# A change to a kernel

A Trainium2 kernel in raw Bass. Each change is traced through the code before it is run; then its result is given, and at the end why.

## The inputs

From the reference program:

~~~python
D_MODEL = 1024
BATCH = 1
SEQ = 256
DEPTH = 1
GLA_HEADS = 4
GLA_DK = 64
GLA_DV = 128
GLA_LOWRANK = 16
GLA_TAU = 16.0
GLA_CHUNK = 64
MOBA_HEADS = 8
MOBA_DH = 64
MOBA_BLOCK = 256
MOBA_TOPK = 3
MOBA_QCHUNK = 128
REL_BUCKETS = 32
REL_MAX_DIST = 128
MEM_LEN = 256
MEM_HEADS = 4
MEM_DH = 128
N_GROUPS = 4
EXPERTS_PER_GROUP = 8
N_EXPERTS = N_GROUPS * EXPERTS_PER_GROUP
TOPK_IN_GROUP = 2
D_EXPERT = 512
MOE_BLOCK = 128
EPS = 1e-6
GLA_QK = GLA_HEADS * GLA_DK
GLA_V = GLA_HEADS * GLA_DV
MOBA_W = MOBA_HEADS * MOBA_DH
MEM_W = MEM_HEADS * MEM_DH
IN_SPLITS = (GLA_QK, GLA_QK, GLA_V, GLA_V, GLA_LOWRANK, MOBA_W, MOBA_W, MOBA_W, D_MODEL, D_MODEL)
D_IN = sum(IN_SPLITS)
SPLIT_POINTS = tuple(sum(IN_SPLITS[:i + 1]) for i in range(len(IN_SPLITS) - 1))
DEPTH_2 = 2
DIFF_HEADS = 4
DIFF_HEAD_DIM = 64
DIFF_WIDTH = DIFF_HEADS * 2 * DIFF_HEAD_DIM
SB_HEADS = 8
SB_HEAD_DIM = 64
SB_WIDTH = SB_HEADS * SB_HEAD_DIM
IN_COLS = 3 * DIFF_WIDTH + 3 * SB_WIDTH + 2 * D_MODEL
def setup_inputs(seed=0):
    out = dict(first_inputs(seed))
    for name, value in second_inputs(seed + 1).items():
        if name != "x":
            out[name + "_2"] = value
    return out
def setup_inputs(seed=0):
    import zlib
    import numpy as np
    out = dict(_drawn_inputs(seed))
    spreads = {}
    factors = {'g_mem': 4.167,
     'g_cross': 3.888,
     'b_gate_2': 8.0,
     'diff_subln_2': 4.814,
     'norm_ffn_2': 3.074,
     'norm_final_2': 8.043,
     'g_moe': 3.242,
     'b_router_group': 8.0,
     'b_router_expert': 3.523}
    for name, (base, spread) in spreads.items():
        noise = np.random.default_rng([zlib.crc32(name.encode()), seed]).standard_normal(out[name].shape)
        drawn = base * np.exp(spread * noise) if base else spread * noise
        out[name] = __import__('jax').numpy.asarray(drawn.astype(out[name].dtype))
    for name, factor in factors.items():
        out[name] = (out[name] * factor).astype(out[name].dtype)
    return out
~~~

## The kernel

This version passes the check below. Parts that the changes do not touch are left out, as marked.

~~~python
import math
from contextlib import ExitStack
import concourse.bass as bass
import numpy as np
from concourse import mybir
F32 = mybir.dt.float32
F32R = mybir.dt.float32r
BF16 = mybir.dt.bfloat16
I32 = mybir.dt.int32
U32 = mybir.dt.uint32
ALU = mybir.AluOpType
ACT = mybir.ActivationFunctionType
AX = mybir.AxisListType.X
P = 128
T = 256
TB = T // P
D = 1024
KT = D // P
EPS = 1e-6
BIG = 1.0e30
HALF = 512
NE = 32
PAIRS = NE // 2
SLOTS = 32
# ... lines 25 to 28 left out
RING = 6
# ... lines 30 to 44 left out
NROWS = _n
# ... lines 46 to 49 left out
        at, n = table[name]
# ... lines 51 to 124 left out
    plan, use = {}, [0] * 8
    bank = 0
# ... lines 127 to 129 left out
        bank = (bank + 1) % 8
    for i, name in enumerate(["n_moe", "route"] + [f"ht{i}" for i in range(4)] + ["rank"]):
        at = (i + 1) % 4
# ... lines 133 to 138 left out
    bank = 0
# ... lines 140 to 142 left out
        bank = (bank + 1) % 8
# ... lines 144 to 156 left out
CHUNK = {}
LAST_GROUP = {}
for _i, (_name, _g) in enumerate(FIRST_CHUNKS):
    CHUNK[_name] = (_i % RAW, _i // RAW)
# ... lines 161 to 165 left out
ALL_CHUNKS = list(CHUNK)
SPLIT = list(ALL_CHUNKS)
# ... lines 168 to 170 left out
def build(nc, a, out):
    with ExitStack() as ctx:
        def sb(name, shape, dt=F32):
            return ctx.enter_context(nc.sbuf_tensor(name, shape, dt))
        def sem(name):
            return ctx.enter_context(nc.semaphore(name))
        tail_hn = sb("tail_hn", [P, 4096])
        tail, hn = tail_hn[:, 0:2048], tail_hn[:, 2048:4096].rearrange("p (k n) -> p k n", k=KT)
        xres = sb("xres", [P, KT, T])
# ... lines 180 to 182 left out
        SQ = sb("SQ", [P, 2048])
        TMP = sb("TMP", [P, 1536])
        sm = sb("sm", [P, 96])
        cnt = sb("cnt", [P, 1], I32)
        with ExitStack() as over:
            hx, G, SZ, KV, ring = (over.enter_context(nc.sbuf_tensor(n, [P, w], F32)) for n, w in (
# ... lines 189 to 193 left out
            ring = ring[:, :].rearrange("p (s n) -> p s n", s=RING)
# ... lines 195 to 198 left out
        parts = sb("parts", [P, 4, 4096], F32R)
        ps = [ctx.enter_context(nc.psum_tensor(f"bank{i}", [P, HALF], F32)) for i in range(8)]
# ... lines 201 to 212 left out
        ident, later, earlier, ones, m64, iota = (const(ca, CA, n) for n in CA)
        rope, cosT, sinT, causal, strict = (const(cb, CB, n) for n in CB)
        eps_col, eps2_col = sm[:, 0:1], sm[:, 92:93]
        both_gains, both_weight = gcol[:, NROWS:NROWS + 8], sm[:, 76:84]
        def gain(name, k):
            at, n = ROWS[name]
            return gcol[:, at + k:at + k + 1]
# ... lines 220 to 230 left out
        z_parts = (view(SKr, 2048, KT, T), view(SKr, 0, KT, T))
# ... lines 232 to 234 left out
        ffn_root, final_root = SQ[:, 1024:1280], SQ[:, 0:256]
# ... lines 236 to 270 left out
        selT, gsil, hidT = KV[:, 384:640], view(KV, 640, 4, 2 * SLOTS), view(KV, 896, 4, 2 * SLOTS)
# ... lines 272 to 277 left out
        zero, ones_b, later_b = (TMP[:, at:at + n].bitcast(BF16) for at, n in ((1104, 68), (1172, 64), (1236, 64)))
# ... lines 279 to 284 left out
        lam_s, lam_e, lam, subs = sm[:, 64:68], sm[:, 68:72], sm[:, 72:74], sm[:, 74:75]
        dq, dk, dv = view(G, 0, 4, T), view(G, 1024, 4, T), view(G, 2048, TB, HALF)
        bq, bk, bv = view(G, 3072, 4, T), view(G, 4096, 4, T), view(G, 5120, TB, HALF)
        od = dq
# ... lines 289 to 293 left out
        y_out = view(G, 0, TB, D)
# ... lines 295 to 299 left out
        bank_full = [sem(f"bank_full{i}") for i in range(8)]
        bank_free = [sem(f"bank_free{i}") for i in range(8)]
        slot_landed = [sem(f"slot_landed{i}") for i in range(RAW)]
        store_landed = [sem(f"store_landed{i}") for i in range(5)]
        over_landed = [sem(f"over_landed{i}") for i in range(3)]
        tail_landed, const_in, rows_in, mem_in, x_in, bias_in, small_in, router_in, cb_in, lam_in = (
            sem(n) for n in ("tail_landed", "const_in", "rows_in", "mem_in", "x_in", "bias_in", "small_in",
                             "router_in", "cb_in", "lam_in"))
        urow_masked, urow_stored, hankel_in = sem("urow_masked"), sem("urow_stored"), sem("hankel_in")
        high_made, low_made, down_used = sem("high_parts_made"), sem("low_parts_made"), sem("down_chunk_used")
        hn_high, hn_split, z_high, z_split = sem("hn_high"), sem("hn_split"), sem("z_high"), sem("z_split")
        hid_high, hid_split = sem("hid_high"), sem("hid_split")
        first_high, first_split, second_high = sem("first_out_high"), sem("first_out_split"), sem("second_out_high")
        hid_silu, hid_scaled = sem("hid_silu"), sem("hid_scaled")
        last_landed = [sem(f"last_down_landed{i}") for i in range(2)]
        first_landed, weight_ready, weight_root = sem("first_half_landed"), sem("weight_ready"), sem("weight_root")
        xg_ready, xg_high, xg_split = sem("x_by_gain"), sem("x_by_gain_high"), sem("x_by_gain_split")
        dve_chain, act_chain = sem("dve_chain"), sem("act_chain")
        eps_ready, sq_ready, h_ready = sem("eps_ready"), sem("sq_ready"), sem("h_ready")
        gla_softplus, gla_diffs, gla_exps, gla_scaled = (sem(n) for n in ("gla_softplus", "gla_diffs", "gla_exps", "gla_scaled"))
        hsq_ready, og_ready, merged_ready = sem("hsq_ready"), sem("og_ready"), sem("merged_ready")
        logit_ready, exp_ready, prob_ready = sem("logit_ready"), sem("exp_ready"), sem("prob_ready")
        z_sig, rotated = sem("z_sigmoid"), sem("rotated")
# ... lines 323 to 329 stand in the diff
        sum_made, mean_made, last_root = sem("sum_made"), sem("mean_made"), sem("last_root_made")
        y_gained, y_first, y_second = sem("y_gained"), sem("y_first_half"), sem("y_second_half")
        sq_summed, tok_root_ready, masks_made = sem("sq_summed"), sem("tok_root_ready"), sem("masks_made")
        blank, passed, iota_moved = sem("blank"), sem("passed"), sem("iota_moved")
        sb_logs, sb_rem, sb_exp, sb_prob = (sem(n) for n in ("sb_logs", "sb_rem", "sb_exp", "sb_prob"))
        lam_sums, lam_exps, out_done = sem("lam_sums"), sem("lam_exps"), sem("out_done")
        moe_sems = []
        for tag in ("", "over_"):
            moe_sems.append({n: sem(tag + n) for n in (
                "used", "gather_done", "guT_done", "selT_done",
                "gu_a", "gu_d", "silu_made", "sel_made", "selw_made", "xe_out", "hidT_out", "selT_out", "y_out")})
        def b(name):
            return ps[PLAN[name][0]]
        def full(eng, name):
            eng.wait_ge(bank_full[PLAN[name][0]], PLAN[name][1] + 1)
# ... lines 345 to 347 left out
        def fin(ins, name):
            ins.then_inc(bank_full[PLAN[name][0]], 1)
        def emptied(eng, name):
            eng.wait_ge(bank_free[PLAN[name][0]], PLAN[name][1] + 1)
# ... lines 352 to 358 left out
        def landed(eng, name):
            slot, use = CHUNK[name]
            short = sum(16 for n in ("ckv_k", "dq.0") if slot == CHUNK[n][0] and use >= CHUNK[n][1])
            eng.wait_ge(slot_landed[slot], 32 * (use + 1) - short)
        block = ctx.enter_context(nc.Block())
        @block.sync
        def _(sp):
# ... lines 366 to 380 left out
            def released(name):
                i = ALL_CHUNKS.index(name)
                before = ALL_CHUNKS[i - RAW] if i >= RAW else None
                if before in SPLIT:
                    sp.wait_ge(low_made, 2 * SPLIT.index(before) + 2)
# ... lines 386 to 414 left out
            def fill(pair, part_of, store, landed_sem, late_sem=None, slots=(0, 1)):
                for j in slots:
# ... lines 417 to 419 left out
                    if late_sem is None:
# ... lines 421 to 423 left out
                if late_sem is not None:
# ... lines 425 to 432 left out
            sp.wait_ge(low_made, 2 * SPLIT.index("cq") + 2)
# ... lines 434 to 437 left out
            sp.wait_ge(low_made, 2 * SPLIT.index("co") + 2)
# ... lines 439 to 462 left out
            for l in range(LAYERS):
                off2 = dict(dq=0, dk=512, dv=1024, sq=1536, sk=2048, sv=2560, ga0=3072, ga1=3584, gb0=4096, gb1=4608)
                for i, (name, _) in enumerate(LAYER_CHUNKS):
# ... lines 466 to 484 left out
                    if l + 1 == LAYERS and name == "ffn4":
                        sp.wait_ge(hn_split, 4 * SPLIT_NORMS.index("n_ffn" + f".{l}") + 4)
# ... lines 487 to 490 left out
            for tb in range(TB):
                sp.wait_ge(y_first, tb + 1)
                sp.wait_ge(y_second, tb + 1)
                sp.dma_start(out[0, tb * P:(tb + 1) * P, :], y_out[:, tb, :]).then_inc(out_done, 16)
# ... lines 495 to 507 left out
        def _(pe):
            mm, tr = nc.tensor.matmul, nc.tensor.transpose
            def linear_f(chunk, src, names, h_at, first=0):
                landed(pe, chunk)
                w = wide[CHUNK[chunk][0]]
                for j, name in enumerate(names):
                    room(pe, name)
                    for half in range(2):
                        mt = 2 * (first + j) + half
                        for k in range(KT):
                            if mt == 0:
                                pe.wait_ge(h_ready, h_at + k + 1)
                            m = mm(b(name)[:, T * half:T * half + T], w[:, k, P * mt:P * mt + P], src[:, k, :],
                                   start=k == 0, stop=k == KT - 1)
                    fin(m, name)
            PASSES = ((0, 1), (0, 0), (1, 0))
            def ready(chunk, k, nk=8):
                if k % (nk // 2) == 0:
                    pe.wait_ge(low_made, 2 * SPLIT.index(chunk) + k // (nk // 2) + 1)
            def split_tile(chunk, src, name, mt):
                half = mt % 2
                if half == 0:
                    room(pe, name)
                for k in range(KT):
                    ready(chunk, k)
                    for i, (ws, xs) in enumerate(PASSES):
                        m = mm(b(name)[:, T * half:T * half + T], part(chunk, ws)[:, k, P * mt:P * mt + P], src[xs][:, k, :],
                               start=k == 0 and i == 0, stop=k == KT - 1 and i == 2)
                if half:
                    fin(m, name)
            def split_by_turns(chunk, src, names, fresh):
# ... lines 539 to 560 stand in the diff
                    if j == 0 and fresh:
                        split_by_turns(chunk, src, [name], fresh)
                    else:
                        split_tile(chunk, src, name, 2 * j)
                        split_tile(chunk, src, name, 2 * j + 1)
            def hn_fresh(name):
                return hn_split, 4 * SPLIT_NORMS.index(name)
            def group_f(chunk, name, j):
                split_tile(chunk, hn_parts, name, 2 * j)
                split_tile(chunk, hn_parts, name, 2 * j + 1)
            def split_t(chunk, names, src=hn_parts, between=None):
                for tb, name in enumerate(names):
# ... lines 573 to 575 left out
                    for k in range(KT):
                        ready(chunk, k)
                        for i, (xs, ws) in enumerate(PASSES):
                            m = mm(b(name)[:, :], src[xs][:, k, P * tb:P * tb + P], part(chunk, ws)[:, k, :],
                                   start=k == 0 and i == 0, stop=k == KT - 1 and i == 2)
                    fin(m, name)
            def norm_sum(name):
                room(pe, name)
                if name in ADDED:
                    pe.wait_ge(sq_added, 3 * ADDED.index(name) + 3)
                for k in range(2 if name in ADDED else KT):
                    if name not in ADDED and k % 2 == 0:
                        pe.wait_ge(sq_ready, 4 * NORMS.index(name) + k // 2 + 1)
# ... lines 589 to 740 left out
            def merge_out(sfx, chunks, second, n):
                for chunk, src, names in ((chunks[0] + sfx, first_parts, "pa"), (chunks[1] + sfx, second_parts, "pb")):
                    for j in range(4):
                        name = f"{names}{j}{sfx}"
                        room(pe, name)
                        for half in range(2):
                            mt = 2 * j + half
# ... lines 748 to 797 left out
            def route_logits(ks):
                for k in ks:
                    pe.wait_ge(h_ready, 8 * NORMS.index("n_moe") + k + 1)
# ... lines 801 to 813 left out
            for j in range(4):
                name = f"cw{j}"
                room(pe, name)
                for ks in (range(3), (3,)):
                    for half in range(2):
                        for k in ks:
# ... lines 820 to 822 left out
                            for i, (ws, xs) in enumerate(PASSES):
                                m = mm(b(name)[:, T * half:T * half + T], part("co", ws)[:, k, P * (2 * j + half):P * (2 * j + half) + P],
                                       oc_parts[xs][:, k, :], start=half == 0 and k == 0 and i == 0, stop=half == 1 and k == 3 and i == 2,
                                       skip_group_check=True)
# ... lines 827 to 832 left out
            pe.wait_ge(sq_ready, 4 * NORMS.index("n_moe") + 4)
# ... lines 834 to 840 left out
            def start_from_residual(tiles):
                for ft in tiles:
                    mm(ps[4 + ft // 2][:, T * (ft % 2):T * (ft % 2) + T], ident, xres[:, ft, :], start=ft % 2 == 0, stop=False,
                       skip_group_check=True)
# ... lines 845 to 865 left out
            def combine():
                for c in range(4):
                    for half in range(2):
                        r, ft = 64 * half, 4 * half + c
# ... lines 870 to 877 left out
            def pair(s, n, g, store_of, landed_of, first=False, last=False):
                pe.wait_ge(s["xe_out"], g + 1)
                for e in range(2):
# ... lines 881 to 889 left out
                    if e == 0:
                        if not first:
                            pe.wait_ge(s["y_out"], n + 1)
# ... lines 893 to 907 left out
                for kk in range(4):
                    if last and kk % 2 == 0:
                        pe.wait_ge(last_landed[kk // 2], 32)
                    for c in range(4):
                        half, e = c // 2, c % 2
                        at = D * kk + HALF * half
                        m = mm(ps[3][SLOTS * c:SLOTS * (c + 1), :], hidT[:, kk, SLOTS * e:SLOTS * (e + 1)],
# ... lines 915 to 918 left out
            def main_pair(p):
                pair(s, p, p, lambda j: (3 * p + j) % STORES,
                     lambda j: pe.wait_ge(store_landed[(3 * p + j) % STORES], 32 * ((3 * p + j) // STORES + 1)),
                     p == 0, p == PAIRS - 1)
            def last_pair():
                main_pair(PAIRS - 1)
                pe.wait_ge(s["y_out"], PAIRS + 1)
                combine().then_inc(passed, 1)
            for p in range(PAIRS - 1):
                main_pair(p)
            pe.wait_ge(count_ready, 1)
            most = pe.value_load(cnt[0:1, 0:1], min_val=0, max_val=T)
            with pe.If(most > SLOTS):
                last_pair()
                o = moe_sems[1]
                with pe.Fori(0, OVER_PASSES) as q:
                    pe.wait_ge(blank, q + 2)
                    gather(o, q * (PAIRS + 1))
                    with pe.Fori(0, PAIRS) as p:
                        n = q * PAIRS + p
                        pair(o, n, q * (PAIRS + 1) + p, lambda j: j, lambda j: pe.wait_ge(over_landed[j], n * 32 + 32))
# ... lines 940 to 966 stand in the diff
                pe.wait_ge(hn_split, 4 * SPLIT_NORMS.index("n_attn" + x) + 4)
                split_t("dv" + x, ["dv0" + x, "dv1" + x])
                def diff_scores(h):
                    for i in range(2):
                        causal_scores(f"{('ds', 'de')[i]}{h}{x}", dq, dk, 2 * h + i)
                def diff_turn(h):
                    pe.wait_ge(prob_ready, 12 + 4 * l + h + 1)
                    causal_turn(f"dt{h}{x}", p1[h % 2])
                def diff_out(h):
# ... lines 976 to 981 left out
                if l == 0:
                    norm_sum("n_final")
# ... lines 984 to 1093 left out
        def _(act):
            A = nc.scalar.activation
            chain = [0]
            def link(ins):
                chain[0] += 1
                ins.then_inc(act_chain, 1)
                act.wait_ge(act_chain, chain[0])
# ... lines 1101 to 1113 left out
            def norm_squares(name, src, made=None, beside=None):
                for j in range(4):
                    if made:
                        emptied(act, made[j])
                    A(two(view(SQ, 0, KT, T), j), two(src, j), ACT.Square).then_inc(sq_ready, 1)
                    if beside:
                        beside(j)
            def norm_root(name):
                full(act, name)
                if NORMS.index(name) and name != "n_final":
                    act.wait_ge(h_ready, 8 * NORMS.index(name))
# ... lines 1125 to 1131 left out
            def high(chunk, halves=(0, 1)):
# ... lines 1133 to 1136 left out
                for i in halves:
                    A(parts[:, 2 * (r % 2), 2048 * i:2048 * i + 2048], ring[:, CHUNK[chunk][0], 2048 * i:2048 * i + 2048],
                      ACT.Copy).then_inc(high_made, 1)
            def hn_highs(name, tiles=range(4)):
                for j in tiles:
                    act.wait_ge(h_ready, 8 * NORMS.index(name) + 2 * j + 2)
                    A(two(hn_parts[0], j), two(hn, j), ACT.Copy).then_inc(hn_high, 1)
            def z_highs(n):
                for j in range(4):
                    act.wait_ge(merged_ready, 4 * n + j + 1)
                    A(two(z_parts[0], j), two(z1, j), ACT.Copy).then_inc(z_high, 1)
# ... lines 1148 to 1150 left out
            for j in range(4):
# ... lines 1152 to 1155 left out
                A(SQ[:, 512 * j:512 * j + 512], b(f"mt{j}")[:, :], ACT.Square).then_inc(mem_high, 1)
            landed(act, "ckv_k")
            A(parts[:, 0, 2048:4096], ring[:, CHUNK["ckv_k"][0], 2048:4096], ACT.Copy).then_inc(high_made, 2)
# ... lines 1159 to 1186 left out
            for i, (src, scale) in enumerate(((dmid, 1), (dmid, -1), (dlast, -1), (bcum, 1))):
                A(ex[i], src, ACT.Exp, scale=scale / 16.0).then_inc(gla_exps, 1)
# ... lines 1189 to 1201 left out
            def first_highs(n, o):
                act.wait_ge(og_ready, n + 1)
                for i in range(2):
                    A(two(first_parts[0], i), two(o, i), ACT.Copy).then_inc(first_high, 1)
            def second_highs(name, i):
                full(act, name)
                A(second_parts[0][:, i, :], b(name)[:, 0:T], ACT.Copy).then_inc(second_high, 1)
# ... lines 1209 to 1247 left out
            def cross_beside(j):
                act.wait_ge(h_ready, 8 * NORMS.index("n_cross") + 2 * j + 2)
                A(two(hn_parts[0], j), two(hn, j), ACT.Copy).then_inc(cross_high, 1)
                if j == 1:
                    high("cq")
            def take_oc(h):
                full(act, f"co{h}")
                A(oc_parts[0][:, h, :], b(f"co{h}")[:, 0:T], ACT.Copy).then_inc(oc_high, 1)
# ... lines 1256 to 1258 left out
            def cross_exp(h):
# ... lines 1260 to 1262 left out
                for tb in range(TB):
                    last = A(cprob[h][:, tb, :], b(f"cs{h}")[:, T * tb:T * tb + T], ACT.Exp, bias=nm(i, tb),
                             scale=P ** -0.5, accum_out=sums(i, tb))
# ... lines 1266 to 1285 left out
            def take_gather(s, g):
                act.wait_ge(s["gather_done"], g + 1)
                A(xe, ps[2][:, :].rearrange("p (a b) -> p a b", b=2 * SLOTS), ACT.Copy).then_inc(s["xe_out"], 1)
            def act_pair(s, n, g, last=False):
                act.wait_ge(s["used"], n * 3 + 1)
                A(gu[0].rearrange("s (k p) -> s p k", k=4), ps[0][:, :].rearrange("s (p k) -> s p k", k=4),
                  ACT.Copy).then_inc(s["gu_a"], 1)
# ... lines 1293 to 1295 left out
                A(gsil, ps[1][:, :].rearrange("p (k u s) -> p k u s", k=4, u=2)[:, :, 0, :], ACT.Silu).then_inc(s["silu_made"], 1)
                act.wait_ge(s["used"], n * 3 + 3)
                A(y, ps[3][:, :], ACT.Copy).then_inc(s["y_out"], 1)
            s = moe_sems[0]
            take_gather(s, 0)
            for p in range(PAIRS):
                if p == PAIRS - 1:
                    act.wait_ge(count_ready, 1)
                    most = act.value_load(cnt[0:1, 0:1], min_val=0, max_val=T)
                act_pair(s, p, p, p == PAIRS - 1)
            with act.If(most > SLOTS):
                o = moe_sems[1]
                with act.Fori(0, OVER_PASSES) as q:
                    take_gather(o, q * (PAIRS + 1))
# ... lines 1310 to 1325 stand in the diff
                last.then_inc(sq_ready, 1)
            high("dk.0")
            for l in range(LAYERS):
                x = f".{l}"
                def xg_highs(j):
                    act.wait_ge(xg_ready, 8 * (l - 1) + 2 * j + 2)
                    A(two(z_parts[0], j), two(hn, j), ACT.Copy).then_inc(xg_high, 1)
                if l:
                    norm_squares("n_attn" + x, xres, [f"fo{j}.{l - 1}" for j in range(4)], xg_highs)
                    high("dk" + x)
                norm_root("n_attn" + x)
                high("dv" + x)
                hn_highs("n_attn" + x)
                if l == 0:
                    for j in range(4):
                        emptied(act, f"acc{j}")
                    norm_squares("n_final", xres)
                    act.wait_ge(lam_sums, 1)
                    A(lam_e, lam_s, ACT.Exp).then_inc(lam_exps, 1)
                emptied(act, "dk1" + x)
                high("sq" + x)
# ... lines 1347 to 1435 left out
                for j in range(11):
# ... lines 1437 to 1439 left out
                    A(two(hid_parts[0], j), hid_raw[j % 3], ACT.Copy).then_inc(hid_high, 1)
# ... lines 1441 to 1450 left out
            A(tail_parts[0], tail_w, ACT.Copy).then_inc(tail_high, 1)
# ... lines 1452 to 1456 left out
            def last_sqrt(tb):
                act.wait_ge(sum_made, 2 * tb + 2)
                act.wait_ge(mean_made, tb + 1)
                A(tok_root[:, tb:tb + 1], sq_sum[:, 2 * tb + 1:2 * tb + 2], ACT.Sqrt, bias=sq_mean[:, tb:tb + 1],
                  scale=1.0 / D).then_inc(last_root, 1)
            def last_first_half(tb):
                act.wait_ge(tok_root_ready, 2 + tb)
                act.wait_ge(y_gained, tb + 1)
                A(y_out[:, tb, 0:HALF], y_out[:, tb, 0:HALF], ACT.Copy, scale=tok_root[:, tb:tb + 1]).then_inc(y_first, 1)
# ... lines 1466 to 1474 left out
        def _(dve):
            v = nc.vector
            chain = [0]
            def link(ins):
                chain[0] += 1
                ins.then_inc(dve_chain, 1)
                dve.wait_ge(dve_chain, chain[0])
# ... lines 1482 to 1495 left out
            def norm_apply(name, src, dst, row, at=0):
                emptied(dve, name)
                link(v.reciprocal(root, root))
                for k in range(KT):
                    v.scalar_tensor_tensor(dst[:, k, :], src[:, k, :], gain(row, at + k), root, ALU.mult, ALU.mult).then_inc(h_ready, 1)
# ... lines 1501 to 1504 left out
            def hn_low(name, j):
                dve.wait_ge(hn_high, 4 * SPLIT_NORMS.index(name) + j + 1)
                v.tensor_tensor(two(hn_parts[1], j), two(hn, j), two(hn_parts[0], j).bitcast(F32), ALU.subtract).then_inc(hn_split, 1)
            def add_squares(name, j):
                if name == "n_mem":
                    dve.wait_ge(mem_high, j + 1)
                else:
                    dve.wait_ge(sq_ready, 4 * NORMS.index(name) + j + 1)
                if j > 1:
                    dve.wait_ge(sq_added, 3 * ADDED.index(name) + j - 1)
                v.tensor_tensor(SQ[:, 0:512], SQ[:, 512 * j:512 * j + 512], SQ[:, 0:512], ALU.add).then_inc(sq_added, 1)
            def gain_apply(row, at, j, ready=h_ready):
                for k in (2 * j, 2 * j + 1):
                    v.tensor_scalar(hn[:, k, :], xres[:, k, :], gain(row, at + k), None, ALU.mult).then_inc(ready, 1)
            def over_tiles(t):
                return t.rearrange("p (a c) -> p a c", a=1).to_broadcast([P, 2, T])
            def low(chunk, halves=(0, 1), beside=False):
                r = SPLIT.index(chunk)
                for i in halves:
                    if not beside:
                        dve.wait_ge(high_made, 2 * r + i + 1)
                    at = slice(2048 * i, 2048 * i + 2048)
                    v.tensor_tensor(parts[:, 2 * (r % 2) + 1, at], ring[:, CHUNK[chunk][0], at],
                                    parts[:, 2 * (r % 2), at].bitcast(F32), ALU.subtract).then_inc(low_made, 1)
# ... lines 1529 to 1538 left out
            v.tensor_tensor(both_gains, gains_of("g_final"), first_attn, ALU.mult)
            v.tensor_tensor(both_weight, gains_of("g_final"), gains_of("g_final"), ALU.mult).then_inc(weight_ready, 1)
            def mem_low(j):
                dve.wait_ge(mem_high, j + 1)
                for half in range(2):
                    k = 2 * j + half
                    last = v.scalar_tensor_tensor(mem_parts[1][:, k, :], b(f"mt{j}")[:, T * half:T * half + T], gain("g_mem", k),
                                                  mem_parts[0][:, k, :].bitcast(F32), ALU.mult, ALU.subtract)
                freed(last, f"mt{j}")
            def first_weights(at):
                link(v.tensor_copy(parts[:, 0, at:at + 1024], ring[:, CHUNK["ckv_k"][0], at:at + 1024]))
                return v.tensor_tensor(parts[:, 1, at:at + 1024], ring[:, CHUNK["ckv_k"][0], at:at + 1024],
# ... lines 1551 to 1557 stand in the diff
            low("ckv_k", [1])
            mem_low(3)
            full(dve, "bucket")
            dve.wait_ge(urow_masked, 1)
            freed(v.tensor_copy(urow[:, 0:T], b("bucket")[0:8, 0:T]), "bucket")
            for j in range(1, 4):
                add_squares("n_mem", j)
            low("ckv_v")
            for j in range(4):
                take(f"xt{j}", two(xres, j))
            emptied(dve, "n_mem")
            v.reciprocal(mem_root, mem_root).then_inc(mem_root_ready, 1)
# ... lines 1570 to 1574 left out
            low("qk", [0])
# ... lines 1576 to 1579 left out
            norm_apply("n_mix", xres, hn, "g_mix")
            low("qk", [1])
            low("v")
# ... lines 1583 to 1602 left out
            v.tensor_tensor(chunks(dlast), chunks(bcum), chunks(bcum)[:, :, 63:64].to_broadcast([P, 8, 64]), ALU.subtract).then_inc(gla_diffs, 1)
# ... lines 1604 to 1677 left out
            def head_apply(o, names, h, col):
                emptied(dve, names[h // 2])
                link(v.reciprocal(hroot[:, h, :], hroot[:, h, :]))
                return v.scalar_tensor_tensor(o[:, h, :], o[:, h, :], col, hroot[:, h, :], ALU.mult, ALU.mult)
            def first_lows(n, o):
                for i in range(2):
                    dve.wait_ge(first_high, 2 * n + i + 1)
                    v.tensor_tensor(two(first_parts[1], i), two(o, i), two(first_parts[0], i).bitcast(F32), ALU.subtract).then_inc(first_split, 1)
            def second_lows(name, n, i):
                dve.wait_ge(second_high, 4 * n + i + 1)
                freed(v.tensor_tensor(second_parts[1][:, i, :], b(name)[:, 0:T], second_parts[0][:, i, :].bitcast(F32), ALU.subtract), name)
# ... lines 1689 to 1693 left out
            for h in range(2, 8):
# ... lines 1695 to 1700 left out
                if h < 6:
                    last = head_apply(og, ["gn0", "gn1"], h - 2, gain("g_gla_head", h - 2))
                if h == 5:
                    link(last)
                    emptied(dve, "r0")
                    emptied(dve, "r1")
                    v.tensor_tensor(og, og, rg, ALU.mult).then_inc(og_ready, 1)
                if h < 6:
                    low("zm0" if h < 4 else "zm1", [h % 2])
            low("proj_gla")
# ... lines 1711 to 1717 stand in the diff
                v.tensor_tensor(two(z_parts[1], j), two(z1, j), two(z_parts[0], j).bitcast(F32), ALU.subtract).then_inc(z_split, 1)
            def cross_low(j):
                dve.wait_ge(cross_high, j + 1)
                v.tensor_tensor(two(hn_parts[1], j), two(hn, j), two(hn_parts[0], j).bitcast(F32), ALU.subtract).then_inc(cross_split, 1)
            def merge(x, n):
                for z, names, c in ((z1, "pa", 2 * n + 1), (z2, "pb", 2 * n + 2)):
                    dve.wait_ge(z_sig, c)
                    for j in range(4):
                        name = f"{names}{j}{x}"
                        if names == "pb" and j == 0:
                            low("out0" + x, [0])
                        full(dve, name)
                        freed(v.tensor_tensor(two(z, j), src_of(name, two(z, j)), two(z, j), ALU.mult), name)
                        if names == "pa" and j < 2:
                            low(("proj_sb" if x else "proj_moba") + x, [j])
                        if names == "pb":
                            emptied(dve, name)
                            v.tensor_tensor(two(z1, j), two(z1, j), two(z2, j), ALU.add).then_inc(merged_ready, 1)
                            if j == 0:
                                low("out0" + x, [1])
# ... lines 1738 to 1800 left out
            v.memset(selT, 0.0).then_inc(blank, 1)
# ... lines 1802 to 1806 left out
            for j in range(4):
# ... lines 1808 to 1810 left out
                if j in (1, 2):
                    dve.wait_ge(sq_ready, 4 * NORMS.index("n_moe") + j + 1)
# ... lines 1813 to 1817 left out
            v.memset(y, 0.0).then_inc(moe_sems[0]["y_out"], 1)
# ... lines 1819 to 1821 left out
            v.reciprocal(tok_root, tok_root).then_inc(tok_root_ready, 1)
# ... lines 1823 to 1839 left out
            v.tensor_tensor(d4, lg4, bc(gm, 4), ALU.subtract).then_inc(route_diff, 1)
# ... lines 1841 to 1851 left out
            v.tensor_tensor(dm, m2, m1, ALU.subtract).then_inc(route_diff, 1)
# ... lines 1853 to 1864 left out
            def dve_pair(s, n, g, p, last=False):
# ... lines 1866 to 1875 left out
                v.tensor_copy(selT, ps[3][:, 0:T]).then_inc(s["selT_out"], 1)
                dve.wait_ge(s["used"], n * 3 + 2)
                v.tensor_copy(gu[1].rearrange("s (k p) -> s p k", k=4),
                              ps[0][:, :].rearrange("s (p k) -> s p k", k=4)).then_inc(s["gu_d"], 1)
# ... lines 1880 to 1892 left out
            link(v.reciprocal(w1, pg))
# ... lines 1894 to 1898 left out
            for p in range(PAIRS):
                dve_pair(s, p, p, p, p == PAIRS - 1)
            most = dve.value_load(cnt[0:1, 0:1], min_val=0, max_val=T)
            with dve.If(most > SLOTS):
                o = moe_sems[1]
                v.memset(sm[:, 1:2], 0.0).then_inc(o["y_out"], 1)
                with dve.Fori(0, OVER_PASSES) as q:
                    dve.wait_ge(passed, q + 1)
                    v.memset(selT, 0.0).then_inc(blank, 1)
                    v.tensor_scalar(iota, iota, float(SLOTS), None, ALU.add).then_inc(iota_moved, 1)
                    dve.wait_ge(iota_moved, q + 1)
# ... lines 1910 to 1926 stand in the diff
                if j:
                    add_squares("n_attn.0", j)
            low("dk.0")
            dve.wait_ge(lam_in, 16)
            lp = lamt.rearrange("p (a b) c -> p a b c", b=2)
            link(v.tensor_tensor(lamt[:, 0:8:2, :], lamt[:, 0:8:2, :], lamt[:, 1:8:2, :], ALU.mult))
            v.reduce_sum(lam_s, lamt[:, 0:8:2, :], AX).then_inc(lam_sums, 1)
            for l in range(LAYERS):
                x = f".{l}"
                lam_init = 0.8 - 0.6 * math.exp(-0.3 * l)
                name = "n_attn" + x
                if l:
# ... lines 1939 to 1947 left out
                    low("dk" + x)
                emptied(dve, name)
                link(v.reciprocal(root, root))
                take_scaled("dq0" + x, two(dq, 0), over_tiles(root))
                take_scaled("dq1" + x, two(dq, 1), over_tiles(root))
                for j in range(4):
                    if l:
                        v.tensor_tensor(two(hn, j), two(hn, j), over_tiles(root), ALU.mult).then_inc(h_ready, 2)
                    else:
                        for k in (2 * j, 2 * j + 1):
                            v.scalar_tensor_tensor(hn[:, k, :], xres[:, k, :], both_gains[:, k:k + 1], root,
                                                   ALU.mult, ALU.mult).then_inc(h_ready, 1)
# ... lines 1960 to 1962 left out
                take_scaled("dk0" + x, two(dk, 0), over_tiles(root))
                take_scaled("dk1" + x, two(dk, 1), over_tiles(root))
# ... lines 1965 to 1992 left out
                def diff_norm(h):
# ... lines 1994 to 2000 left out
                    for j, (at, to) in enumerate(((0, P), (P, 384))):
                        last = v.scalar_tensor_tensor(p1[h % 2][:, at:to], p1[h % 2][:, at:to], recs(i, j), p2[h % 2][:, at:to],
                                                      ALU.mult, ALU.subtract)
                    last.then_inc(prob_ready, 1)
                def take_do(h):
                    full(dve, f"do{h}{x}")
                    freed(v.tensor_copy(od[:, h, :], b(f"do{h}{x}")[:, 0:T]), f"do{h}{x}")
                def diagonals(t):
                    return t.rearrange("p (a c) -> p a c", c=P)[:, 0:3:2, :]
                def sb_logs_of(h):
                    name = f"bz{h}{x}"
                    dve.wait_ge(sb_logs, 8 * l + h + 1)
                    lb, lr = lbeta[h % 2], lrem[h % 2]
                    link(v.scalar_tensor_tensor(lb, lb, -1.0, stick[h % 4], ALU.mult, ALU.subtract))
                    freed(v.scalar_tensor_tensor(lr, b(name)[:, 0:384], -(64 ** -0.5), lb, ALU.mult, ALU.add), name)
                    emptied(dve, name)
                    v.tensor_tensor(diagonals(lr), diagonals(lr), diagonals(strict), ALU.mult).then_inc(sb_rem, 1)
                def sb_add(h):
                    name = f"ba{h}{x}"
                    full(dve, name)
                    freed(v.tensor_tensor(lbeta[h % 2], b(name)[:, 0:384], lbeta[h % 2], ALU.add), name)
# ... lines 2022 to 2042 stand in the diff
                take("sv1" + x, bv[:, 1, :])
# ... lines 2044 to 2049 stand in the diff
                low("ga1" + x, [0])
                sb_logs_of(1)
                sb_add(0)
                sb_mask(0)
                low("ga1" + x, [1])
                take_do(3)
                emptied(dve, "do3" + x)
                head_squares(od)
                for h in range(8):
                    if h < 7:
                        sb_add(h + 1)
# ... lines 2061 to 2073 stand in the diff
                        low("gb1" + x, [h - 2])
                    if h >= 6:
                        low("proj_diff" + x, [h - 6])
                first_lows(l + 1, od)
                second_lows("bo3" + x, l + 1, 3)
                merge(x, l + 1)
                hn_low("n_ffn" + x, 3)
                add_squares("n_ffn" + x, 3)
                low("ffn1" + x)
                emptied(dve, "n_ffn" + x)
                link(v.reciprocal(ffn_root, ffn_root))
                by_root = over_tiles(ffn_root)
                for j in range(11):
# ... lines 2087 to 2092 left out
                    v.tensor_tensor(two(hid_parts[1], j), hid_raw[j % 3], two(hid_parts[0], j).bitcast(F32), ALU.subtract).then_inc(hid_split, 1)
                    low(SPLIT[SPLIT.index(f"ffn{j}{x}") + 2])
                for c in range(5 if l + 1 < LAYERS else 3):
                    if c < 4:
                        low(SPLIT[SPLIT.index(f"down{c}{x}") + 2])
            dve.wait_ge(tail_high, 1)
            v.tensor_tensor(tail_parts[1], tail_w, tail_parts[0].bitcast(F32), ALU.subtract).then_inc(tail_split, 1)
# ... lines 2100 to 2104 left out
            def last_gain(tb):
                emptied(dve, f"fo{2 * tb}.{LAYERS - 1}")
                v.tensor_tensor(y_out[:, tb, 0:HALF], x_last[:, D * tb:D * tb + HALF], gain_row[:, 0:HALF], ALU.mult).then_inc(y_gained, 1)
# ... lines 2108 to 2110 left out
            def last_root_of(tb):
                dve.wait_ge(last_root, tb + 1)
                v.reciprocal(tok_root[:, tb:tb + 1], tok_root[:, tb:tb + 1]).then_inc(tok_root_ready, 1)
# ... lines 2114 to 2153 left out
~~~

## The check

Each version is built for the chip and then run in the instruction-level simulator with its race detector on. The run must end, and the outputs must be finite and agree with the reference within bounds. A version can fail by a data race, a semaphore race, a deadlock, NaN or inf, wrong values, a read of memory that it has not written, or a refusal by the build. The simulator fills memory that was never written with NaN and refuses most reads of bytes that still belong to an earlier tile.

## Change 1, to the kernel above

~~~diff
--- before.py
+++ after.py
@@ -323,7 +323,8 @@
         route_diff, route_exp, mask_ready, keys_ready, count_ready = (sem(n) for n in (
             "route_diff", "route_exp", "mask_ready", "keys_ready", "count_ready"))
         sq_added = sem("squares_added")
-        first_quarter = sem("first_quarter_split")
+        first_quarter = {"ckv_k": sem("first_quarter_split"), "dq.0": sem("dq_first_quarter_split")}
+        exit_high, exit_split, dq_high = sem("exit_high"), sem("exit_split"), sem("dq_second_quarter_high")
         first_mem_landed, mem_high, mem_root_ready = sem("first_mem_half_landed"), sem("mem_high"), sem("mem_root_ready")
         cross_high, cross_split, oc_high = sem("cross_high"), sem("cross_split"), sem("cross_out_high")
         gain_in, x_turned, tail_high, tail_split = sem("gain_in"), sem("x_turned"), sem("tail_high"), sem("tail_split")
@@ -539,22 +540,27 @@
                 for name in names:
                     room(pe, name)
                 for j in range(4):
-                    if fresh:
+                    if fresh and fresh[0] is exit_split:
+                        pass
+                    elif fresh:
                         pe.wait_ge(fresh[0], fresh[1] + j + 1)
                     else:
                         emptied(pe, f"mt{j}")
-                    for mt in range(2 * len(names)):
+                    for mt, ks in (((mt, (2 * j, 2 * j + 1)) for mt in range(2 * len(names))) if not fresh or fresh[0] is not exit_split else
+                                   ((mt, (k,)) for k in (2 * j, 2 * j + 1) for mt in range(2 * len(names)))):
                         at = T * (mt % 2)
-                        for k in (2 * j, 2 * j + 1):
-                            if chunk == "ckv_k" and k < 2:
-                                pe.wait_ge(first_quarter, 1)
+                        for k in ks:
+                            if fresh and fresh[0] is exit_split:
+                                pe.wait_ge(exit_split, k + 1)
+                            if chunk in first_quarter and k < 2:
+                                pe.wait_ge(first_quarter[chunk], 1)
                             else:
                                 pe.wait_ge(low_made, 2 * SPLIT.index(chunk) + k // 4 + 1)
                             for i, (ws, xs) in enumerate(PASSES):
                                 m = mm(b(names[mt // 2])[:, at:at + T], part(chunk, ws)[:, k, P * mt:P * mt + P], src[xs][:, k, :],
                                        start=mt % 2 == 0 and k == 0 and i == 0, stop=mt % 2 == 1 and k == KT - 1 and i == 2,
                                        skip_group_check=True)
-                        if j == 3 and mt % 2:
+                        if j == 3 and mt % 2 and ks[-1] == KT - 1:
                             fin(m, names[mt // 2])
             def split_f(chunk, src, names, fresh=None):
                 for j, name in enumerate(names):
@@ -940,27 +946,33 @@
                     pe.wait_ge(o["y_out"], q * PAIRS + (PAIRS + 1))
                     combine().then_inc(passed, 1)
                     pe.wait_ge(o["xe_out"], (q + 1) * (PAIRS + 1))
+                for i in range(4):
+                    m = mm(ps[4 + i][:, 0:1], zero[0:P, 0:P], zero[:, P:P + 1], start=False, stop=True, skip_group_check=True)
+                    fin(m, f"acc{i}")
             with pe.Else():
-                last_pair()
-            for i in range(4):
-                m = mm(ps[4 + i][:, 0:1], zero[0:P, 0:P], zero[:, P:P + 1], start=False, stop=True, skip_group_check=True)
-                fin(m, f"acc{i}")
+                main_pair(PAIRS - 1)
+                pe.wait_ge(s["y_out"], PAIRS + 1)
+                for i in range(4):
+                    for ft in (2 * i, 2 * i + 1):
+                        r, c = 64 * (ft // 4), ft % 4
+                        m = mm(ps[4 + i][:, T * (ft % 2):T * (ft % 2) + T], y[r:r + 64, P * c:P * c + P], selT[r:r + 64, :],
+                               start=False, stop=ft % 2 == 1, skip_group_check=True)
+                    fin(m, f"acc{i}")
             for l in range(LAYERS):
                 x = f".{l}"
                 if l:
-                    split_by_turns("dq" + x, z_parts, ["dq0" + x], (xg_split, 4 * l))
+                    split_by_turns("dq" + x, z_parts, ["dq0" + x], (xg_split, 4 * (l - 1)))
                     norm_sum("n_attn" + x)
                     split_tile("dq" + x, z_parts, "dq1" + x, 2)
                     split_tile("dq" + x, z_parts, "dq1" + x, 3)
                 else:
-                    split_by_turns("dq" + x, z_parts, ["dq0" + x, "dq1" + x], (xg_split, 0))
+                    split_by_turns("dq" + x, z_parts, ["dq0" + x, "dq1" + x], (exit_split, 0))
                     norm_sum("n_attn" + x)
                 split_f("dk" + x, z_parts, ["dk0" + x, "dk1" + x])
-                for name in ("dq0", "dq1", "dk0", "dk1"):
-                    emptied(pe, name + x)
                 pe.wait_ge(cb_in, 16)
                 for i, (t, name) in enumerate(((dq, "rq"), (dk, "rk"))):
                     for j in range(2):
+                        emptied(pe, f"d{name[1]}{j}{x}")
                         room(pe, f"{name}{j}{x}")
                         m = mm(b(f"{name}{j}{x}")[:, :], rope, t[:, 2 * j:2 * j + 2, :], start=True, stop=True)
                         fin(m, f"{name}{j}{x}")
@@ -1310,16 +1322,22 @@
                     with act.Fori(0, PAIRS) as p:
                         act_pair(o, q * PAIRS + p, q * (PAIRS + 1) + p)
             act.wait_ge(weight_root, 1)
+            def exit_highs(j):
+                full(act, f"acc{j}")
+                for k in (2 * j, 2 * j + 1):
+                    A(z_parts[0][:, k, :], b(f"acc{j}")[:, T * (k % 2):T * (k % 2) + T], ACT.Copy,
+                      scale=both_gains[:, k:k + 1]).then_inc(exit_high, 1)
+            dq_at, dq_pair = CHUNK["dq.0"][0], 2 * (SPLIT.index("dq.0") % 2)
+            exit_highs(0)
+            act.wait_ge(first_landed, 16)
+            A(parts[:, dq_pair, 1024:2048], ring[:, dq_at, 1024:2048], ACT.Copy).then_inc(dq_high, 1)
+            exit_highs(1)
+            exit_highs(2)
+            landed(act, "dq.0")
+            A(parts[:, dq_pair, 2048:4096], ring[:, dq_at, 2048:4096], ACT.Copy).then_inc(high_made, 2)
+            exit_highs(3)
             for j in range(4):
-                full(act, f"acc{j}")
-                for half in range(2):
-                    last = A(z_parts[0][:, 2 * j + half, :], b(f"acc{j}")[:, T * half:T * half + T], ACT.Copy,
-                             scale=both_gains[:, 2 * j + half:2 * j + half + 1])
-                last.then_inc(xg_high, 1)
-            landed(act, "dq.0")
-            A(parts[:, 2 * (SPLIT.index("dq.0") % 2), 2048:4096], ring[:, CHUNK["dq.0"][0], 2048:4096], ACT.Copy).then_inc(high_made, 2)
-            for j in range(4):
-                act.wait_ge(xg_split, j + 1)
+                act.wait_ge(exit_split, 2 * j + 2)
                 for half in range(2):
                     last = A(SQ[:, T * (2 * j + half):T * (2 * j + half) + T], b(f"acc{j}")[:, T * half:T * half + T], ACT.Square,
                              scale=both_weight[:, 2 * j + half:2 * j + half + 1])
@@ -1551,7 +1569,7 @@
                                        parts[:, 0, at:at + 1024].bitcast(F32), ALU.subtract)
             mem_low(0)
             dve.wait_ge(first_mem_landed, 16)
-            first_weights(0).then_inc(first_quarter, 1)
+            first_weights(0).then_inc(first_quarter["ckv_k"], 1)
             mem_low(1)
             first_weights(1024).then_inc(low_made, 1)
             mem_low(2)
@@ -1711,7 +1729,7 @@
             first_lows(0, og)
             second_lows("mo3", 0, 3)
             def xg_low(l, j):
-                dve.wait_ge(xg_high, 4 * l + j + 1)
+                dve.wait_ge(xg_high, 4 * (l - 1) + j + 1)
                 v.tensor_tensor(two(z_parts[1], j), two(hn, j), two(z_parts[0], j).bitcast(F32), ALU.subtract).then_inc(xg_split, 1)
             def z_low(n, j):
                 dve.wait_ge(z_high, 4 * n + j + 1)
@@ -1910,17 +1928,25 @@
                     select(o, 0)
                     with dve.Fori(0, PAIRS) as p:
                         dve_pair(o, q * PAIRS + p, q * (PAIRS + 1) + p, p)
+            dq_at, dq_pair = CHUNK["dq.0"][0], 2 * (SPLIT.index("dq.0") % 2)
+            def exit_lows(j):
+                for k in (2 * j, 2 * j + 1):
+                    dve.wait_ge(exit_high, 2 * j + 2)
+                    v.scalar_tensor_tensor(z_parts[1][:, k, :], b(f"acc{j}")[:, T * (k % 2):T * (k % 2) + T], both_gains[:, k:k + 1],
+                                           z_parts[0][:, k, :].bitcast(F32), ALU.mult, ALU.subtract).then_inc(exit_split, 1)
+            def dq_low(at, high):
+                return v.tensor_tensor(parts[:, dq_pair + 1, at:at + 1024], ring[:, dq_at, at:at + 1024],
+                                       high.bitcast(F32), ALU.subtract)
             dve.wait_ge(first_landed, 16)
-            link(v.tensor_copy(parts[:, 2 * (SPLIT.index("dq.0") % 2), 0:2048], ring[:, CHUNK["dq.0"][0], 0:2048]))
-            low("dq.0", [0], beside=True)
-            for j in range(4):
-                dve.wait_ge(xg_high, j + 1)
-                for half in range(2):
-                    last = v.scalar_tensor_tensor(z_parts[1][:, 2 * j + half, :], b(f"acc{j}")[:, T * half:T * half + T],
-                                                  both_gains[:, 2 * j + half:2 * j + half + 1],
-                                                  z_parts[0][:, 2 * j + half, :].bitcast(F32), ALU.mult, ALU.subtract)
-                last.then_inc(xg_split, 1)
+            link(v.tensor_copy(parts[:, dq_pair, 0:1024], ring[:, dq_at, 0:1024]))
+            dq_low(0, parts[:, dq_pair, 0:1024]).then_inc(first_quarter["dq.0"], 1)
+            exit_lows(0)
+            dve.wait_ge(dq_high, 1)
+            dq_low(1024, parts[:, dq_pair, 1024:2048]).then_inc(low_made, 1)
+            exit_lows(1)
+            exit_lows(2)
             low("dq.0", [1])
+            exit_lows(3)
             for j in range(4):
                 dve.wait_ge(sq_ready, 4 * NORMS.index("n_attn.0") + j + 1)
                 take(f"acc{j}", two(xres, j))
@@ -2022,21 +2048,23 @@
                 def sb_mask(h):
                     dve.wait_ge(sb_exp, 8 * l + h + 1)
                     v.tensor_tensor(diagonals(stick[h % 4]), diagonals(stick[h % 4]), diagonals(strict), ALU.mult).then_inc(sb_prob, 1)
+                def final_apply(ks):
+                    for k in ks if l == 0 else ():
+                        v.scalar_tensor_tensor(xres[:, k, :], xres[:, k, :], gain("g_final", k), final_root,
+                                               ALU.mult, ALU.mult).then_inc(h_ready, 1)
                 diff_logits(0)
                 diff_norm(0)
                 low("sk" + x)
                 diff_logits(1)
+                if l == 0:
+                    emptied(dve, "n_final")
+                    link(v.reciprocal(final_root, final_root))
                 diff_norm(1)
                 low("sv" + x)
                 take_do(0)
-                if l == 0:
-                    emptied(dve, "n_final")
-                    link(v.reciprocal(final_root, final_root))
-                    for k in range(KT):
-                        v.scalar_tensor_tensor(xres[:, k, :], xres[:, k, :], gain("g_final", k), final_root,
-                                               ALU.mult, ALU.mult).then_inc(h_ready, 1)
                 full(dve, "dt0" + x)
                 diff_logits(2)
+                final_apply(range(4))
                 diff_norm(2)
                 low("ga0" + x)
                 take("sv0" + x, bv[:, 0, :])
@@ -2044,6 +2072,7 @@
                 take_do(1)
                 full(dve, "dt1" + x)
                 diff_logits(3)
+                final_apply(range(4, KT))
                 diff_norm(3)
                 sb_logs_of(0)
                 take_do(2)
@@ -2061,13 +2090,15 @@
                         sb_mask(h + 1)
                     if h in (2, 4, 6):
                         second_lows(f"bo{h // 2 - 1}{x}", l + 1, h // 2 - 1)
+                    if h == 2:
+                        head_apply(od, ["dn0" + x, "dn1" + x], 0, subs)
                     if h in (0, 2, 4):
                         sb_logs_of(h + 2)
                         sb_logs_of(h + 3)
                     if h < 2:
                         low("gb0" + x, [h])
-                    for i in {4: (0,), 5: (1, 2), 6: (3,)}.get(h, ()):
-                        last = head_apply(od, ["dn0" + x, "dn1" + x], i, subs)
+                    if h in (4, 5, 6):
+                        last = head_apply(od, ["dn0" + x, "dn1" + x], h - 3, subs)
                     if h == 6:
                         last.then_inc(og_ready, 1)
                     if h in (2, 3):
~~~

### Trace

1. The hunks, in order.
 - Semaphores: `first_quarter` becomes a dict of two, and `exit_high`, `exit_split`, `dq_high` are added.
 - `split_by_turns`: for `exit_split` the order becomes k outer, mt inner. Waits are per k, and `fin` is gated on `ks[-1] == KT - 1`.
 - PE exit: zero matmuls with `fin` go into `If`. `Else` combines per bank 4..7 with its own `fin`. `xg_split` is rebased to `4 * (l - 1)`, and the rope `emptied` waits move into the loop.
 - ACT: `exit_highs` in four pieces, plus the second quarter of dq.0.
 - DVE: ckv_k uses its dict entry, `xg_high` is rebased, and `exit_lows` and `dq_low` are added.
 - DVE layer loop: `final_apply` split 4+4, the final root's reciprocal moved earlier, and head 0's `head_apply` moved to h == 2.

2. Does the reordered loop start and finish each bank correctly? With names dq0 and dq1, j=0 yields (0,(0,)),(1,(0,)),(2,(0,)),(3,(0,)), then k=1. `start` holds at mt 0 and mt 2 for k=0, i=0. The mt 1 and mt 3 halves then find clear bits and overwrite, as the Trainium skill's page on PSUM describes. At j=1, k=2 and 3 accumulate. At j=3, k=6 gives `ks[-1]` = 6 and no `fin`. k=7 gives `fin` at mt 1 (dq0) and mt 3 (dq1), one each, on the matmul carrying `stop`. In the other form `ks[-1]` is 7 at j=3, so its `fin` count is unchanged.

3. Are the weight waits complete? A chunk row is 8 x 512 columns, so k<2 is columns 0:1024. DVE links the copy of that quarter, and its low part increments `first_quarter["dq.0"]`. k=2,3 wait `low_made` at 2*index+1, raised by `dq_low(1024,...)` after `dve.wait_ge(dq_high, 1)`. k=4..7 wait 2*index+2, raised by `low("dq.0", [1])`, which waits `high_made` 2*index+2. ACT still adds 2 and DVE still adds two increments in total, so later counts hold. The ring slot cannot be reused before ACT's quarter is read, because `dq_high` precedes both `low_made` increments.

4. Can ACT write `parts[:, dq_pair, 1024:2048]` too early? It does so after `exit_highs(0)`, hence after `full(act, "acc0")`, and after `first_landed` 16. The old code let DVE write that quarter with no acc wait, so the new write has a stronger one. Source columns 1024:2048 belong to the half that the old copy 0:2048 took under the same semaphore.

5. Do ACT and DVE meet in an acc bank? ACT reads acc j twice, giving `exit_high` 2j+2. DVE waits exactly 2j+2 before either read. ACT's Square waits `exit_split` 2j+2: 2, 4, 6, 8 for j=0..3, so DVE has left bank j. `take(f"acc{j}"...)` waits `sq_ready`. Each bank is handed over serially, and `exit_lows` takes only one PSUM tensor.

6. A cycle between ACT and DVE? ACT: highs 0, dq quarter, highs 1, highs 2, `high_made`, highs 3. DVE: quarter, lows 0, `dq_high`, lows 1 and 2, `low [1]`, lows 3. Every DVE wait on ACT names an earlier ACT item, and ACT waits on `exit_split` only after all its highs. PE waits on neither before the acc `fin`s. The order has no cycle.

7. PE exit arithmetic. Old combine: r = 64*half, ft = 4*half + c. New: ft=0 gives r=0, c=0; ft=3 gives r=0, c=3; ft=5 gives r=64, c=1; ft=7 gives r=64, c=3. Bank 4+i equals 4+ft//2. Banks 4 and 5 take only rows 0-63 in this group and 6 and 7 only rows 64-127, so two row tiles do not share a bank. `passed` is no longer raised in `Else`. Its printed waiter, `dve.wait_ge(passed, q + 1)`, is inside `If`. Each acc gets one `fin` on either branch.

8. The new overlap: acc0 becomes full while acc1..3 still need `y` and `selT`. During that time ACT writes `z_parts[0][:, 0:2, :]`, and DVE writes `z_parts[1]` and the dq parts. Formerly every acc `fin` followed the whole combine. Does `z_parts`, in `SKr`, overlap `y` or `selT = KV[:, 384:640]`? The lines declaring `SKr` and `y` are left out, so the printed code neither closes nor proves this. SQ is safe even if `y` were there, since the Squares follow `full` of acc3. This is the riskiest place.

9. Rebased xg counts: for l=1, `xg_highs` raises 1..4, `xg_low` waits 4*0+j+1, and PE waits (xg_split, 0)+j+1. Layer 0 no longer raises either semaphore, so the counts match. `xg_ready` already used 8*(l-1).

10. Rope: `name[1]` is q or k, so `emptied` names dq0, dq1, dk0, dk1. The matmul reads tiles 2j and 2j+1 of dq or dk, which the corresponding `take_scaled` wrote. DVE's order dq0, dq1, hn, dk0, dk1 matches PE's need, and PE's dk matmuls are already issued.

11. `final_apply`: the reciprocal is linked, then 4 and 4 tiles raise `h_ready` by 8 in total. No other printed `h_ready` increment falls between them. `final_root` is SQ[:, 0:256], and the printed writer `head_squares(od)`, if it writes SQ, comes after both halves. The earlier `emptied(dve, "n_final")` depends on ACT's root, whose position is left out.

12. Head apply: h=2 does head 0; h=4, 5, 6 do heads 1, 2, 3; each is scaled once. `og_ready` rides on the last DVE write. `head_squares(od)` precedes in the code, and `head_apply` waits `emptied` of dn0, so its read of head 0 comes first. `emptied` of dn0 now comes two turns earlier; the dn sums and roots on PE and ACT are left out, but they follow `head_squares`, issued before the h loop.

13. Weighing: counts, banks and indices agree on every printed line, and four more semaphores are small growth. The unresolved risk is the aliasing in step 8, which would be a data race if `z_parts` covers `selT` or `y`; the dn0 wait is second. The riskiest access whose order is printed is DVE's read of acc j beside ACT's, closed by `dve.wait_ge(exit_high, 2 * j + 2)`. The forecast is a pass, with a race as the main alternative.

Verdict before the run: it passes the check (chance of passing: 66 in 100).

### Result

The version passed the check. It also gave the right result on a Trainium2 chip.

## Why change 1 passed

A near version failed with a data race:

~~~text
PsumBankConflict: PSUM bank conflict (core 0): DVE READ(bank4) and the earlier Activation READ(bank4) both use PSUM bank 4, partitions 0-31, and nothing orders them: the earlier instruction is Activation instruction #227 and engine DVE is only synchronized with Activation instructions through #226.
Prior Instruction I-11569 : ACT Activation out=[dt.float32r@SKr_set+2304:[[6144, 128], [1, 256]]] in=[dt.float32@bank4_set+256:[[512, 128], [1, 256]], 0, dt.float32@gcol_set+121:[[128, 128], [1, 1]], 0] func=ActivationFunctionType.Copy  update:S[exit_high]++1
[cut]
~~~

From that version to this one:

~~~diff
--- before.py
+++ after.py
@@ -1932,5 +1932,5 @@
             def exit_lows(j):
                 for k in (2 * j, 2 * j + 1):
-                    dve.wait_ge(exit_high, k + 1)
+                    dve.wait_ge(exit_high, 2 * j + 2)
                     v.scalar_tensor_tensor(z_parts[1][:, k, :], b(f"acc{j}")[:, T * (k % 2):T * (k % 2) + T], both_gains[:, k:k + 1],
                                            z_parts[0][:, k, :].bitcast(F32), ALU.mult, ALU.subtract).then_inc(exit_split, 1)
~~~

The place most likely to break is the shared read of each acc bank. `exit_highs(j)` on ACT reads both halves of `b(f"acc{j}")` and raises `exit_high` once per half. `exit_lows(j)` on DVE then reads the same bank. `dve.wait_ge(exit_high, 2 * j + 2)` stands before both DVE reads, so DVE starts only after ACT's second read has completed.

The near version waited `k + 1`. For k = 0 that is 1, which ACT's first half satisfies while its second is still running. The message shows this pair: the ACT Copy reads `bank4_set+256` (acc0's second half) and writes `SKr_set+2304` (2048 + 256, so k = 1), with `update:S[exit_high]++1`. DVE is ordered only through Activation instruction #226, and that Copy is #227. The halves are disjoint, but the bank is one.

The deciding rule is in the message, and the Trainium skill's PSUM page agrees: two engines on one bank and 32-partition quadrant collide, reads against reads included, whatever the columns. By that page the near version could harm a chip run; on a chip it is not run.

In the other direction, ACT's Square waits `exit_split` at `2 * j + 2`, and `take(f"acc{j}", two(xres, j))` waits `sq_ready`.

The trace in hindsight. The forecast was right. Step 5 decided it: it counted `exit_high` to 2j+2, set that against both DVE reads, and step 13 named this same access as the riskiest whose order is printed. 

Step 8 left open whether `z_parts` overlaps `y` or `selT`, and steps 11 and 12 left open the n_final root and the dn sums, because the deciding lines are left out. The passing run with the race detector reports no fault at any of them, and the chip run gave the right result. The printed lines alone still do not show the `SKr` layout.

To carry over. When a change splits a PSUM bank's hand-over between ScalarE and VectorE into per-half semaphore increments, check that the second engine's wait covers the first engine's last access to the whole bank, not just the half it reads next.
